# A change to a kernel

A Trainium2 kernel in Tile. Each change is traced through the code before it is run; then its result is given, and at the end why.

## The inputs

From the reference program:

~~~python
D_MODEL = 1024
BATCH = 1
SEQ = 128
DEPTH = 2
DEC_BATCH = 1
DEC_SEQ = 512
PAST_LEN = 128
GRID_W = 64
HEAD_DIM = 64
N_HEADS_A = 16
N_KV_A = 4
WINDOW = 128
BLOCK = 128
N_HEADS_B = 16
WIN_R = 8
WIN_C = 16
D_FF = 2816
CONV_W = 3
ROPE_BASE = 10000.0
EPS = 1e-6
SCALE = HEAD_DIM ** -0.5
N_A = (DEPTH + 1) // 2
N_B = DEPTH // 2
kernel_name = 'hybrid_prefix_diffusion_step'
_drawn_inputs = setup_inputs
def setup_inputs(seed: int = 0) -> dict:
    key = jax.random.key(seed)
    ks = jax.random.split(key, 26)
    f32 = jnp.float32
    def nrm(k, shape, scale):
        return jax.random.normal(k, shape, f32) * scale
    qkv_a = (N_HEADS_A + 2 * N_KV_A) * HEAD_DIM
    qkv_b = 3 * N_HEADS_B * HEAD_DIM
    return {
        'x_prompt': nrm(ks[0], (BATCH, SEQ, D_MODEL), 1.0),
        'x_sample': nrm(ks[1], (DEC_BATCH, DEC_SEQ, D_MODEL), 1.0),
        'cache_k_a': nrm(ks[2], (DEC_BATCH, N_A, PAST_LEN, N_KV_A, HEAD_DIM), 1.0),
        'cache_v_a': nrm(ks[3], (DEC_BATCH, N_A, PAST_LEN, N_KV_A, HEAD_DIM), 1.0),
        'cache_k_b': nrm(ks[4], (DEC_BATCH, N_B, PAST_LEN, N_HEADS_B, HEAD_DIM), 1.0),
        'cache_v_b': nrm(ks[5], (DEC_BATCH, N_B, PAST_LEN, N_HEADS_B, HEAD_DIM), 1.0),
        'c': nrm(ks[6], (DEC_BATCH, D_MODEL), 1.0),
        'c_ctx': nrm(ks[7], (D_MODEL,), 1.0),
        'norm_attn_w': 1.0 + nrm(ks[8], (DEPTH, D_MODEL), 0.05),
        'norm_ffn_w': 1.0 + nrm(ks[9], (DEPTH, D_MODEL), 0.05),
        'w_ada': nrm(ks[10], (DEPTH, D_MODEL, 6 * D_MODEL), D_MODEL ** -0.5),
        'b_ada': nrm(ks[11], (DEPTH, 6 * D_MODEL), 0.02),
        'w_qkv_a': nrm(ks[12], (N_A, D_MODEL, qkv_a), D_MODEL ** -0.5),
        'q_norm_a': 1.0 + nrm(ks[13], (N_A, HEAD_DIM), 0.05),
        'k_norm_a': 1.0 + nrm(ks[14], (N_A, HEAD_DIM), 0.05),
        'sink_a': nrm(ks[15], (N_A, N_HEADS_A), 0.5),
        'w_o_a': nrm(ks[16], (N_A, N_HEADS_A * HEAD_DIM, D_MODEL), (N_HEADS_A * HEAD_DIM) ** -0.5),
        'w_qkv_b': nrm(ks[17], (N_B, D_MODEL, qkv_b), D_MODEL ** -0.5),
        'q_norm_b': 1.0 + nrm(ks[18], (N_B, HEAD_DIM), 0.05),
        'k_norm_b': 1.0 + nrm(ks[19], (N_B, HEAD_DIM), 0.05),
        'rpb_b': nrm(ks[20], (N_B, N_HEADS_B, 2 * WIN_R - 1, 2 * WIN_C - 1), 0.5),
        'w_o_b': nrm(ks[21], (N_B, N_HEADS_B * HEAD_DIM, D_MODEL), (N_HEADS_B * HEAD_DIM) ** -0.5),
        'w_up': nrm(ks[22], (DEPTH, D_MODEL, 2 * D_FF), D_MODEL ** -0.5),
        'conv_w': nrm(ks[23], (DEPTH, CONV_W, 2 * D_FF), 0.5),
        'conv_b': nrm(ks[24], (DEPTH, 2 * D_FF), 0.02),
        'w_down': nrm(ks[25], (DEPTH, D_FF, D_MODEL), D_FF ** -0.5),
    }
def setup_inputs(seed=0):
    import zlib
    import numpy as np
    out = dict(_drawn_inputs(seed))
    spreads = {}
    factors = {'q_norm_a': 8.0, 'sink_a': 64.0, 'q_norm_b': 8.0, 'conv_b': 4.026}
    for name, (base, spread) in spreads.items():
        noise = np.random.default_rng([zlib.crc32(name.encode()), seed]).standard_normal(out[name].shape)
        drawn = base * np.exp(spread * noise) if base else spread * noise
        out[name] = __import__('jax').numpy.asarray(drawn.astype(out[name].dtype))
    for name, factor in factors.items():
        out[name] = (out[name] * factor).astype(out[name].dtype)
    return out
~~~

## The kernel

This version passes the check below. Parts that the changes do not touch are left out, as marked.

~~~python
from contextlib import ExitStack
from itertools import chain
import numpy as np
import concourse.bass as bass
import concourse.tile as tile
from concourse import bass_utils, mybir
from concourse.masks import make_identity
F32 = mybir.dt.float32
F32R = mybir.dt.float32r
AF = mybir.ActivationFunctionType
OP = mybir.AluOpType
AX = mybir.AxisListType
PSUM = bass.MemoryType.PSUM
DRAM = bass.MemoryType.DRAM
P = 128
D = 1024
NS = 512
T = 640
NT = 5
HD = 64
NF = 22
EPS = 1e-6
NEG = -1.0e30
TU = 47
PAT = {"A0": "QQQQQQQQATT", "A1": "QQAQAQQAQQTQT", "A2": "QQAQAQQAQQTQT", "A3": "QSQQQASQQSTQSQATA", "AT": "VSOVSOVSOVSOVOVO" "TVSOVSOTVSOVSOVOVO" "VSOVSOVSOVSOVO" "OOOVOV",
       "a0": "QSSQQVVVSASVQVQTVQQQTQ", "a1": "SSQVVQQAVSVQSQQVQTVQQT", "a2": "SSQQVVAQSVQQSVVQTQVQQT",
       "a3": "QVSSQQQAVSVVSVQVQQQTQT", "a4": "SSQQVVQSSQVAVQVVQTQQTQ",
# ... lines 28 to 34 stand in the diff
class Trunk:
# ... lines 36 to 42 stand in the diff
        if space is not None:
            kw["space"] = space
        if space is not DRAM:
            kw["reuse_waits"] = "tile"
        if side is not None:
            kw["side"] = side
        return ctx.enter_context(self.tc.tile_pool(**kw))
    def setup(self):
        nc, I = self.nc, self.I
        cp = self.cp = self.pool(self.top, "const")
# ... lines 53 to 60 left out
        self.ident = cp.tile([P, P], F32, name="ident")
        make_identity(nc, self.ident)
        self.identr = cp.tile([P, P], F32R, name="identr")
        nc.vector.tensor_copy(self.identr, self.ident)
        self.normw = cp.tile([P, 2, 2, 8], F32, name="normw")
        nc.sync.dma_start(self.normw, I["normw"])
        self.bcol = cp.tile([P, 2, 48], F32, name="bcol")
        nc.sync.dma_start(self.bcol, I["bcol"])
# ... lines 69 to 80 stand in the diff
        self.act_pin = ld
    def dep(self, ins, on):
        self.tc.add_manual_dep(
            ins.ins, on.ins.name,
            mybir.DependencyInfo(mybir.DependencyClass.NoSync, mybir.DependencyReason.DATA),
            reason="order")
    def dma(self, out, in_):
        i = self.nc.sync.dma_start(out, in_)
        if self.dma_chain:
            self.tc.keep_in_program_order(i)
        return i
    def mm(self, out, lhsT, rhs, start, stop):
        i = self.nc.tensor.matmul(out, lhsT, rhs, start=start, stop=stop)
        if self.chain:
            self.tc.keep_in_program_order(i)
        return i
    def tr(self, out, in_, idn):
        i = self.nc.tensor.transpose(out, in_, idn)
        if self.chain:
            self.tc.keep_in_program_order(i)
        return i
# ... lines 102 to 113 stand in the diff
        return hi, lo
    def ada_dve(self, l, n):
        nc, ad = self.nc, self.adp
        acc = ad.tile([P, 2, 512], F32, name="adacc", tag="adst", bufs=4)
        for i in range(4):
            st = ad.tile([P, 2, 512], F32, name="adst", tag="adst", bufs=4)
            nc.sync.dma_start(st, self.I["wada"][l, n, i])
            for k in range(2):
                kc = 2 * i + k
                for j in range(2):
                    col = self.cT[:, kc, j:j + 1]
                    if kc == 0:
                        ins = nc.vector.tensor_scalar(acc[:, j], st[:, k], col, None, op0=OP.mult)
# ... lines 127 to 145 stand in the diff
        return st
    def ada_ahead(self, l, blocks, ahead):
        q = []
        for n in blocks:
            for i in range(4):
                q.append(self.ada_tile(self.adp, l, n, i))
                if len(q) > ahead:
                    yield q.pop(0)
        yield from q
    def ada_pe(self, l, n):
        nc, ad = self.nc, self.adp
        row = ad.tile([2, 512], F32, name="adrow", tag="adrow", bufs=1)
# ... lines 158 to 167 left out
        self.ada_done(l, n, row)
        yield
    def ada_done(self, l, n, row):
        nc = self.nc
        if (n // 2) % 3 == 2:
            br = self.adp.tile([2, 512], F32, name="brow", tag="brow", bufs=1)
            nc.sync.dma_start(br, self.I["b_ada"][l, n * 512:n * 512 + 512].partition_broadcast(2))
            nc.vector.tensor_tensor(br, row, br, OP.add)
            nc.sync.dma_start(self.gd[l, n // 6, :, (n % 2) * 512:(n % 2) * 512 + 512], br)
        else:
# ... lines 178 to 186 stand in the diff
            for i in range(4):
                w = self.ada_tile(pool, 0, n, i, "load", 13)
                for q in range(2):
                    self.mm(ps[0:2], self.cT[:, 2 * i + q], w[:, q], start=(i == 0 and q == 0), stop=(i == 3 and q == 1))
                if i == 3:
                    row = self.adp.tile([2, 512], F32, name="adrow", tag="adrow", bufs=1)
                    self.nc.vector.tensor_copy(row, ps[0:2])
                yield
            self.ada_done(0, n, row)
    def first_pre(self, x, t, xT, pool):
        nc = self.nc
        xn = pool.tile([P, D], F32, name="xn", tag="xn", bufs=2)
        ss = self.sm.tile([P, 1], F32, name="nss", tag="nss")
        nc.scalar.activation(xn, x, AF.Square, accum_out=ss)
        nc.vector.tensor_scalar(xn, x, self.rsqrt(ss, 1, D), None, op0=OP.mult)
# ... lines 202 to 210 left out
    def first_post(self, xT, hT, h, a, b, lo_eng, pin=False):
        nc = self.nc
        A = self.abA[(0, 0)]
        for lo, hi, j in ((a, min(b, NS), 0), (max(a, NS), b, 1)):
# ... lines 215 to 225 left out
    def ada_scale(self, l, s, a=0, b=8):
        if a == 0:
            self.abA[(l, s)] = self.cp.tile([P, 2, 8], F32, name=f"abA{l}{s}")
        o = s * 24 + 8
        for j in range(2):
            self.nc.vector.scalar_tensor_tensor(self.abA[(l, s)][:, j, a:b], self.mcol[l][:, j, o + a:o + b], 1.0,
                                                self.normw[:, l, s, a:b], op0=OP.add, op1=OP.mult)
    def load_gate(self, l, s):
        g = self.xp.tile([P, 2, D], F32, name=f"gate{l}{s}", tag="gate", bufs=1)
# ... lines 235 to 239 left out
        for _ in self.rsqrt_steps(ss, n, d, out):
# ... lines 241 to 261 left out
    def new_hT(self, nm):
        return [[self.ap.tile([P, 4, T], F32R, name=f"{nm}_{p}{h}", tag="act") for h in range(2)] for p in range(2)]
    def norm_stat(self, x, pool):
        nc = self.nc
        xn = pool.tile([P, D], F32, name="xn", tag="xn", bufs=self.xn_bufs)
        ss = self.sm.tile([P, 1], F32, name="nss", tag="nss")
        nc.scalar.activation(xn, x, AF.Square, accum_out=ss)
        nc.vector.tensor_scalar(xn, x, self.rsqrt(ss, 1, D), None, op0=OP.mult)
        return xn
    def norm_tr(self, xn, t, perm=False, dn=False):
        if dn:
            ps = [self.psp.tile([P, 4, P], F32, name="ps_nt", tag="dn", bufs=2) for _ in range(2)]
        else:
            ps = self.psp.tile([P, 8, P], F32, name="ps_nt", tag="up", bufs=3)
            ps = ps[:, 0:4], ps[:, 4:8]
        idn = self.perm if (perm and t < 4) else self.ident
# ... lines 278 to 287 stand in the diff
            for c in range(4 * h, 4 * h + 4):
                sc, sh = A[:, j, c:c + 1], self.mcol[l][:, j, o + c:o + c + 1]
                if h == 0:
                    nc.vector.tensor_scalar(tt[:, c], ps[h][:, c % 4], sc, sh, op0=OP.mult, op1=OP.add)
                else:
                    nc.scalar.activation(tt[:, c], ps[h][:, c % 4], AF.Identity, scale=sc, bias=sh)
            src = tt[:, 4 * h:4 * h + 4]
            if perm and t < 4:
                dst = [hT[p][h][:, :, 0:NS].rearrange("p k (q r) -> p k q r", r=8)[:, :, :, 2 * t:2 * t + 2]
                       for p in range(2)]
                src = src.rearrange("p k (q r) -> p k q r", r=2)
            else:
                dst = [hT[p][h][:, :, t * P:(t + 1) * P] for p in range(2)]
# ... lines 301 to 315 stand in the diff
            wh, wl = W[c // 2]
            k = c % 2
            self.mm3(o, hT[0][c // 4][:, c % 4, sl], hT[1][c // 4][:, c % 4, sl],
                     wh[:, k * 384:(k + 1) * 384], wl[:, k * 384:(k + 1) * 384], c == 0, c == 7)
            if c == 7:
                post(ps)
            yield
    def load_group(self, name, g, W=None, t=None):
        which = range(4) if t is None else {0: (0,), 1: (1,), 4: (2, 3)}[t]
        return (W or []) + [self.load_w(self.I[name][g, i], 768, self.wp) for i in which]
    def split_oT(self, of, by_token):
        nc = self.nc
        hi = self.ap.tile([P, 4, T], F32R, name="oh", tag="act")
        lo = self.ap.tile([P, 4, T], F32R, name="ol", tag="act")
# ... lines 330 to 334 left out
    def load_o(self, name, part):
        src = self.I[name][part]
# ... lines 337 to 339 left out
    def o_product(self, ps, hl, W, t):
        hi, lo = hl
        sl = slice(t * P, (t + 1) * P)
# ... lines 343 to 348 left out
    def o_first(self, l, wo, of, xsrc, xdst):
# ... lines 350 to 352 left out
        W = self.load_o(wo, 0)
# ... lines 354 to 369 left out
    def x_update(self, ps, x, t, h, gate, pool_add=True):
        nc = self.nc
        j = 1 if t == 4 else 0
        sl = slice(h * 512, (h + 1) * 512)
        tmp = self.xp.tile([P, 512], F32, name="xtmp", tag="xtmp", bufs=2)
        nc.vector.tensor_tensor(tmp, ps, gate[:, j, sl], OP.mult)
        (nc.gpsimd if pool_add else nc.vector).tensor_tensor(x[:, sl], x[:, sl], tmp, OP.add)
    def proj_part(self, hl, W, xs, t, gate):
        hi, lo = hl
        n = len(W)
        sl = slice(t * P, (t + 1) * P)
        for h in range(2):
            ps = self.psp.tile([P, 512], F32, name="ps_dn", tag="dn", bufs=2)
            cs = slice(h * 512, (h + 1) * 512)
# ... lines 384 to 387 left out
    def a_setup(self, pin=False):
        nc, I, mp = self.nc, self.I, self.mp
# ... lines 390 to 393 left out
        cs = mp.tile([P, 2, 512], F32, name="pexp", tag="pexp", bufs=self.pexp_bufs)
        cs = cs[:, 0].rearrange("p (v t d) -> p v t d", v=2, t=4)
# ... lines 396 to 405 left out
        nc.sync.dma_start(self.kva[:, 0], I["cka"])
        nc.sync.dma_start(self.kva[:, 1], I["cva"])
        self.rope = {}
        for i, nm in enumerate("qk"):
            for v in range(2):
                tb = mp.tile([P, 4, HD], F32, name=f"rope{nm}{v}")
                r = nc.vector.tensor_tensor(tb, cs[:, v], wr[:, i, v][:, None, :].to_broadcast([P, 4, HD]), OP.mult)
                if pin:
# ... lines 414 to 422 stand in the diff
        st = {}
        st["kT"] = mp.tile([P, 2, 768], F32R, name="kTa", tag="kTa", bufs=2)
        st["v"] = mp.tile([P, 6, P], F32R, name="va", tag="va", bufs=2)
        st["q"], st["d"] = {}, {}
        self.split_v(st["v"][:, 5], self.kva[:, 1, g], nc.gpsimd)
        st["c"] = self.a_ksplit(self.kva[:, 0, g])
        return st
    def a_ksplit(self, src):
# ... lines 431 to 437 left out
        ps = self.psp.tile([P, 512], F32, name="ps_tr", tag="tr", bufs=1)
# ... lines 439 to 442 left out
    def a_place(self, st, t):
# ... lines 444 to 448 left out
        pt = self.psp.tile([P, 512], F32, name="ps_tr", tag="tr", bufs=1)
# ... lines 450 to 506 left out
        nm = self.sm.tile([P, 4], F32, name="anm", tag="anm")
# ... lines 508 to 580 left out
    def b_setup(self):
        nc, I, mp = self.nc, self.I, self.mp
        self.qTr = self.ap.tile([P, 2, 2, T], F32R, name="qTr", tag="act")
        self.hsb = self.ap.tile([P, NT, 3, P], F32R, name="hsb", tag="act")
        self.ring = 0
        self.maskB = mp.tile([P, 3, 2, P], F32, name="maskB")
        nc.sync.dma_start(self.maskB, I["maskB"])
        wr = mp.tile([P, 2, HD], F32, name="wrowB")
        nc.sync.dma_start(wr, I["wrowB"].partition_broadcast(P))
        nc.vector.tensor_scalar(wr[:, 0], wr[:, 0], -HD ** -0.5, None, op0=OP.mult)
        self.wB = mp.tile([P, 2, 2, HD], F32, name="wB")
        for i in range(2):
            nc.vector.tensor_copy(self.wB[:, i], wr[:, i][:, None, :].to_broadcast([P, 2, HD]))
        self.bv = mp.tile([P, 9, P], F32, name="bv")
# ... lines 595 to 614 stand in the diff
        sq = ps[:, 0:256]
        nc.scalar.activation(sq, sq, AF.Square)
        for e in range(2):
            self.split_v(st["v"][e][:, t], ps[:, 256 + e * HD:256 + (e + 1) * HD])
        if t == 4:
            vo = self.sm.tile([P, 2, HD], F32, name="kvo", tag="kvo", bufs=1)
            nc.scalar.activation(vo, ps[:, 256:384].rearrange("p (h d) -> p h d", d=HD), AF.Copy)
        ss = self.sm.tile([P, 8], F32, name="ssa", tag="ssa")
        nc.vector.tensor_reduce(out=ss[:, 0:4], in_=sq.rearrange("p (h d) -> p h d", d=HD), axis=AX.X, op=OP.add)
        r = self.rsqrt(ss[:, 0:4], 4, HD)
        nc.gpsimd.tensor_tensor(y, y, r[:, :, None].to_broadcast([P, 4, HD]), OP.mult)
        if t == 4:
            nc.sync.dma_start(self.O["out_4_dram"][0, 0, :, 2 * G:2 * G + 2], st["y"][:, 4, 2:4])
            nc.sync.dma_start(self.O["out_5_dram"][0, 0, :, 2 * G:2 * G + 2], vo)
    def b_head(self, st, e):
        nc, mp = self.nc, self.mp
# ... lines 631 to 644 stand in the diff
        hd["qT"], hd["kT"], hd["ready"], hd["blocks"] = qT, kT, False, 0
        hd["ph"] = mp.tile([P, 13, P], F32R, name="phb", tag="phb", bufs=self.ptb_bufs)
# ... lines 647 to 652 stand in the diff
            else:
                for i in range(3):
                    self.tr(ps[:, i * P:(i + 1) * P].bitcast(F32R), hs[:, t, i], self.identr)
            k = ps[:, 256:384]
            q = ps[:, 0:256].rearrange("p (a d) -> p a d", a=2)
            if t in (0, 1, 2):
                o = (2 * t + 1) * 64
                nc.scalar.activation(qT[:, :, o:o + P], q, AF.Copy)
            elif t == 3:
                nc.scalar.activation(qT[:, :, 448:512], q[:, :, 0:64], AF.Copy)
# ... lines 663 to 675 left out
    B_WIN = {0: (0, 0, (0, 1, 2)), 1: (1, 6, (0, 2, 1)), 2: (3, 6, (0, 2, 1)), 3: (5, 3, (0, 1, 2))}
    BV = ((0, 2, 1, 0), (6, 9, 2, 1), (3, 5, 1, 2))
    def b_bias(self, h, w):
        if w == 0:
            self.base = self.mp.tile([P, 256], F32, name="bbase", tag="bbase", bufs=1)
# ... lines 681 to 684 left out
    def b_score(self, st, i):
# ... lines 686 to 688 left out
        ps = self.psp.tile([P, 512], F32, name="ps_s", tag="s", bufs=2)
        m = self.sm.tile([P, 1], F32, name="bm", tag="bm")
        l = self.sm.tile([P, 1], F32, name="bl", tag="bl")
        if i < 4:
            u0, b0, order = self.B_WIN[i]
# ... lines 694 to 724 left out
    def b_out(self, head, sts, of):
        nc = self.nc
        G, e = head // 2, head % 2
        st = sts[G]["h"][e]
# ... lines 729 to 744 left out
        src = po.rearrange("p (c r) -> p c r", r=8)
# ... lines 746 to 755 left out
    def up(self, hT, W, out):
        ps = self.psp.tile([P, 1024], F32, name="ps_up", tag="up", bufs=3)
        out.append(ps[:, 192:832])
        w = 1024 if len(W) == 1 else 768
        for h in range(2):
            o = ps[:, 192 + h * 320:512 + h * 320]
            sl = slice(h * 320, (h + 1) * 320)
            for c in range(8):
                wh, wl = W[c * P // w]
                ws = slice(c * P % w, c * P % w + P)
                hh, hl = hT[0][c // 4][:, c % 4, sl], hT[1][c // 4][:, c % 4, sl]
                mm = self.mm
                mm(o, wh[:, ws], hh, start=(c == 0), stop=False)
                mm(o, wh[:, ws], hl, start=False, stop=False)
                mm(o, wl[:, ws], hh, start=False, stop=(c == 7))
            yield
    def conv(self, u, f, pool):
        nc = self.nc
        z = pool.tile([P, T], F32, name="z", tag="z", bufs=self.z_bufs)
        w = self.convc[:, f]
        nc.scalar.activation(z, u, AF.Identity, scale=w[:, 1:2], bias=w[:, 3:4])
        for a, b in ((0, NS), (NS, T)):
# ... lines 778 to 784 stand in the diff
        for gi, n in enumerate(groups):
            gh = self.ap.tile([P, 4, T], F32R, name="gh", tag="act")
            gl = self.ap.tile([P, 4, T], F32R, name="gl", tag="act")
            for k in range(n):
                zz = []
                for ff in (f + k, f + k + NF):
                    if first:
# ... lines 792 to 801 stand in the diff
                nc.gpsimd.tensor_tensor(gl[:, k], zz[0], _f(gh[:, k]), OP.subtract)
            last = gi == len(groups) - 1
            if last:
                self.pin_exp(silu)
            W = [self.load_w(self.I["wdown"][l, f + k], 1024, self.wp) for k in range(n)]
# ... lines 807 to 818 stand in the diff
    with ExitStack() as top:
        k = Trunk(nc, tc, I, O, top)
        k.setup()
        adactx = top.enter_context(ExitStack())
        k.adp = k.pool(adactx, "ada")
        xin = [I["x"][t * P:(t + 1) * P] for t in range(NT)]
        if STOP == "B":
            hT = k.new_hT("hB")
            for a in hT[0] + hT[1]:
                nc.vector.memset(_f(a), 0.0)
# ... lines 829 to 835 stand in the diff
        cw = top.enter_context(ExitStack())
        k.wp = k.pool(cw, "wa")
        k.psp = k.pool(c2, "psa", space=PSUM)
        k.tag1, k.tag1_bufs = "tr", 1
        k.chain = k.dma_chain = True
        hT = k.new_hT("hA")
        with ExitStack() as c1:
            sp = k.pool(c1, "start", side="right")
            xT = [k.ap.tile([P, 4, T], F32, name=f"xT{h}", tag="act") for h in range(2)]
            xt, W, sts = [], [], []
            xs_at = {1: 0, 2: 1, 3: 2, 4: 3, 5: 4}
            pre_at = {4: 0, 5: 1, 6: 2, 7: 3, 8: 4}
            for i, _ in enumerate(k.ada_first(sp, (0, 2, 1, 3))):
                if i in xs_at:
                    xt.append(sp.tile([P, D], F32, name="x0", tag="load", bufs=13))
# ... lines 851 to 860 left out
                if i == 14:
                    q0 = k.qkv(hT, W, 0, lambda ps: k.a_post(sts[0], 0, 0, ps))
# ... lines 863 to 868 left out
        with c2:
# ... lines 870 to 875 left out
            steps = ada_queue(k, 0, range(4, 10), k.ada_pe)
# ... lines 877 to 879 left out
            for n in range(21):
# ... lines 881 to 886 left out
                if n in (4, 14):
                    ofs.append(k.ap.tile([P, 4, T], F32, name="of", tag="act"))
                gens = {"T": place, "S": iter(()), "V": iter(()), "Q": iter(()), "A": steps}
# ... lines 890 to 910 left out
                if g < 3 and t in (0, 1, 4):
                    Wn = k.load_group("wqa", g + 1, Wn if t else None, t)
                if t == 4 and g < 3:
                    W = Wn
            k.chain = False
            for _ in steps:
                pass
            k.ada_scale(0, 1)
            if STOP == "A":
# ... lines 920 to 942 stand in the diff
            def score(u):
                st, e, i = sts[u // 10], u // 5 % 2, u % 5
                scs[u] = k.b_score(st["h"][e], i)
                if i in (1, 3, 4) and u < 75:
                    k.b_bias(u // 5 + 1, (1, 3, 4).index(i))
                yield
            def pt(u):
                k.b_pt(sts[u // 10]["h"][u // 5 % 2], u % 5, *scs.pop(u))
# ... lines 951 to 963 stand in the diff
                for u in (base - 2, base - 1):
                    if 0 <= u < 80 and u % 5 == 4:
                        outs = chain(outs, k.b_out(u // 5, sts, ofs[u // 40]))
# ... lines 967 to 973 stand in the diff
                        outs = chain(outs, k.b_out(n, sts, ofs[1]))
                    gens["S"] = chain(*(score(u) for u in range(base + 2, 80)))
                    gens["P"] = chain(*(pt(u) for u in range(base, 80)))
                    gens["V"] = outs
                    gens["O"] = k.o_first(1, "wob", ofs[0], k.xd[1], k.xd[2])
                    run(gens, PAT["BT"])
                if G < 7 and t in (0, 1, 4):
                    Wn = k.load_group("wqb", G + 1, Wn if t else None, t)
                if t == 4:
                    W = Wn
# ... lines 984 to 987 left out
def run(gens, order, only=""):
    for c in order:
        next(gens[c], None)
    for c, g in gens.items():
        if c not in only and c != "A":
            for _ in g:
                pass
def ada_queue(k, l, blocks, how):
    for n in blocks:
        yield from how(l, n)
def finish_layer(k, l, wo, of, xsrc, cw):
    nc = k.nc
    with ExitStack() as c:
        k.xp = k.pool(c, f"x{l}", side="right")
# ... lines 1002 to 1008 stand in the diff
            pm = k.perm = k.cp.tile([P, P], F32, name="perm")
            dv = pm.rearrange("p (h c r) -> p h c r", h=8, r=2)
            sv = k.ident.rearrange("p (r h c) -> p h c r", r=2, h=8)
            nc.vector.tensor_copy(dv[:, 0:7], sv[:, 1:8])
            nc.vector.tensor_copy(dv[:, 7], sv[:, 0])
        xs = []
        for t in range(NT):
            x = k.xp.tile([P, D], F32, name="x", tag="x", bufs=5)
            nc.sync.dma_start(x, xsrc[t])
            xs.append(x)
        hl = k.split_oT(of, l == 0)
        W = k.load_o(wo, 1)
        hT = k.new_hT(f"hF{l}")
# ... lines 1022 to 1031 stand in the diff
                pass
            k.x_update(ps, xs[t], t, h, k.gateo, pool_add=False)
            if h == 1:
                xns[t] = k.norm_stat(xs[t], k.fp)
        first = [], [], []
        ups = []
        ust = k.ap.tile([P, 4 * T], F32, name="ust", tag="act")
        for c_ in ORD.split():
# ... lines 1040 to 1042 left out
            elif c_[0] == "w":
                src = k.I["wup"][l, (0, NF, 1)[i]]
                stage = ust[:, 768 * i:768 * i + 768], (ust[:, 2304:2560] if i == 0 else None)
                ups.append(k.up(hT, [k.load_w(src[:, a:b], b - a, k.wp, None, s)
                                     for a, b, s in ((0, 768, stage[0]), (768, 1024, stage[1]))], first[i]))
            elif c_[0] == "u":
                next(ups[i])
            else:
                product(int(c_[0]), i)
# ... lines 1052 to 1057 stand in the diff
        first = list(first)
        k.chain = False
        if l == 0:
            steps = ada_queue_l0(k)
# ... lines 1062 to 1088 stand in the diff
_OUTS = [(1, 128, 1024), (1, 512, 1024), (1, 1, 128, 4, 64), (1, 1, 128, 4, 64), (1, 1, 128, 16, 64), (1, 1, 128, 16, 64)]
def layout(i):
    a = {k: np.asarray(v) for k, v in i.items()}
# ... lines 1092 to 1096 left out
    o["bcol"] = a["b_ada"].reshape(2, 48, P).transpose(2, 0, 1)
# ... lines 1098 to 1132 left out
    kc = (np.arange(256) // 8)[None, :] - 8
# ... lines 1134 to 1136 left out
        cs = np.clip(cq - 8, 0, 48)
# ... lines 1138 to 1143 left out
    arrays, I, O = {}, {}, {}
    for name, a in layout(inputs).items():
        arrays[f"in_{name}_dram"] = a
        I[name] = nc.dram_tensor(f"in_{name}_dram", a.shape, mybir.dt.from_np(a.dtype), kind="ExternalInput").ap()
    for i, shape in enumerate(_OUTS):
        n = f"out_{i}_dram"
        O[n] = nc.dram_tensor(n, shape, F32, kind="ExternalOutput").ap()
# ... lines 1151 to 1154 left out
~~~

## The check

Each version is built for the chip and then run in the instruction-level simulator with its race detector on. The run must end, and the outputs must be finite and agree with the reference within bounds. A version can fail by a data race, a semaphore race, a deadlock, NaN or inf, wrong values, a read of memory that it has not written, or a refusal by the build. The simulator fills memory that was never written with NaN and refuses most reads of bytes that still belong to an earlier tile. Tile gives a tile its slot at its first write; tiles of one tag take their slots in the order in which the code first writes them, while other ready work may be reordered; a deadlock over slots is found when the kernel is built. The race detector takes semaphore waits and drains, with what follows from them, as order. Queue order serves between TensorE's matmuls and transposes, except in the row-tile case below; on another engine it does not order a compute instruction's write after an earlier compute instruction's read, whatever the distance. It also counts as data races, when nothing orders them, two engines on one PSUM bank and 32-partition quadrant, reads included; two matmuls from different row tiles of one tiling mode into one bank and quadrant; and two Pool instructions in which different Q7 cores both read or both write the same 16 partitions, the cores being counted from each operand's start partition. A wait on an engine's compute instruction covers its earlier compute instructions. Most reads of SBUF or PSUM bytes last written under another tensor's name are refused, padding included.

## Change 1, to the kernel above

~~~diff
--- before.py
+++ after.py
@@ -28,7 +28,9 @@
        "b0": "QSVPQSQHPQVVQQQQ", "b1": "QSQPHPSQQVVQHQQHV", "b2": "QSHPQVSQHPVQHQQVQ",
        "b3": "HHQSVVHSQVQQPQHQPQ", "b4": "SHPQQQVSPQVQHVQQH", "BT": "SPOSPOVSPOVSPOVSPOVSPOV" "HPOHPOHOHOHOHOHOOO" "SOHVSOPHVSPOHVSPOHVSPOHHH" "SPOVSPOVSPOVSPOVSPO" "POOVOVOVOV"}
 STOP = None
-SKP = [0, 0, 1, 1, 1, 2, 2, 1]
+LAG = 18
+LT = (4, 0, 1, 2, 3)
+SKP = [0, 0, 1, 1, 2, 2, 2, 1]
 ORD = "00 10 20 01 11 21 n0 30 n1 40 w0 n2 31 41 w1 u0 n3d w2 u1 n4d u2 u0 u1 u2"
 def _f(ap):
     return ap.bitcast(F32)
@@ -36,7 +38,7 @@
     def __init__(self, nc, tc, I, O, ctx):
         self.nc, self.tc, self.I, self.O = nc, tc, I, O
         self.top = ctx
-        self.act_pin = None
+        self.act_pin = self.q_next = None
         self.chain = self.dma_chain = False
     def pool(self, ctx, name, bufs=1, space=None, side=None):
         kw = dict(name=name, bufs=bufs)
@@ -69,12 +71,10 @@
         self.mcol = [cp.tile([P, 2, 48], F32, name=f"mcol{l}") for l in range(2)]
         self.abA = {}
         self.gd = self.dp.tile([2, 2, 2, D], F32, name="gd")
-        e = cp.tile([P, 4], F32, name="e01f")
+        self.e01 = e = cp.tile([P, 2, 2], F32, name="e01")
         nc.vector.memset(e, 0.0)
-        for j in range(0, 4, 3):
-            nc.vector.memset(e[:, j:j + 1], 1.0)
-        self.e01 = cp.tile([P, 2, 2], F32R, name="e01")
-        nc.vector.tensor_copy(self.e01.rearrange("p a b -> p (a b)"), e)
+        for j in range(2):
+            nc.vector.memset(e[:, j, j:j + 1], 1.0)
     def pin_exp(self, after):
         ld = self.nc.scalar.preload_act_table_set("natural_log_exp_and_others")
         self.dep(ld, after)
@@ -102,12 +102,15 @@
     def load_w(self, src, n, pool, lo_eng=None, stage=None):
         nc = self.nc
         size = self.w_size
+        if isinstance(pool, tuple):
+            hi, lo = pool
+        else:
+            hi, lo = (pool.tile([P, size], F32R, name=nm, tag=nm, bufs=self.w_bufs)[:, 0:n] for nm in ("whi", "wlo"))
         if isinstance(stage, bass.AP):
             st = stage
         else:
             sp, tag, bufs = stage or (pool, "wst", self.wst_bufs)
             st = sp.tile([P, size], F32, name="wst", tag=tag, bufs=bufs)[:, 0:n]
-        hi, lo = (pool.tile([P, size], F32R, name=nm, tag=nm, bufs=self.w_bufs)[:, 0:n] for nm in ("whi", "wlo"))
         self.dma(st, src)
         nc.scalar.activation(hi, st, AF.Copy)
         (lo_eng or nc.gpsimd).tensor_tensor(lo, st, _f(hi), OP.subtract)
@@ -127,19 +130,19 @@
                     else:
                         ins = nc.vector.scalar_tensor_tensor(acc[:, j], st[:, k], col, acc[:, j], op0=OP.mult, op1=OP.add)
                     self.tc.keep_in_program_order(ins)
-            if i < 3:
-                yield
-        hi = ad.tile([P, 2, 512], F32R, name="adhi", tag="adst", bufs=4)
-        lo = ad.tile([P, 2, 512], F32R, name="adlo", tag="adst", bufs=4)
-        nc.scalar.activation(hi, acc, AF.Copy)
-        nc.gpsimd.tensor_tensor(lo, acc, _f(hi), OP.subtract)
+            yield
         ps = self.ps1("ps_ada")
-        for q, (j, a) in enumerate(((0, hi), (0, lo), (1, hi), (1, lo))):
-            self.mm(ps[0:2], self.e01[:, j], a[:, j], start=(q == 0), stop=(q == 3))
-        row = ad.tile([2, 512], F32, name="adrow", tag="adrow", bufs=1)
-        nc.vector.tensor_copy(row, ps[0:2])
-        self.ada_done(l, n, row)
-        yield
+        if (n // 2) % 3 == 2:
+            for j in range(2):
+                self.mm(ps[0:2], self.e01[:, j], acc[:, j], start=(j == 0), stop=(j == 1))
+            row = ad.tile([2, 512], F32, name="adrow", tag="adrow", bufs=1)
+            nc.vector.tensor_copy(row, ps[0:2])
+            self.ada_done(l, n, row)
+        else:
+            for m in range(4):
+                for j in range(2):
+                    self.mm(ps[:, 2 * m + j:2 * m + j + 1], acc[:, j, m * P:(m + 1) * P], self.e01[:, 0, 0:1], True, True)
+            self.ada_cols(l, n, ps)
     def ada_tile(self, pool, l, n, i, tag="adst", bufs=4):
         st = pool.tile([P, 2, 512], F32, name="adst", tag=tag, bufs=bufs)
         self.dma(st, self.I["wada"][l, n, i])
@@ -178,9 +181,11 @@
             pt = self.ps1("ps_ada")
             for m in range(4):
                 self.tr(pt[:, 2 * m:2 * m + 2], row[:, m * P:(m + 1) * P], self.ident[0:2, 0:2])
-            nc.vector.tensor_tensor(self.mcol[l][:, :, 4 * n:4 * n + 4],
-                                    pt[:, 0:8].rearrange("p (m j) -> p j m", j=2),
-                                    self.bcol[:, l, 4 * n:4 * n + 4][:, None, :].to_broadcast([P, 2, 4]), OP.add)
+            self.ada_cols(l, n, pt)
+    def ada_cols(self, l, n, ps):
+        self.nc.vector.tensor_tensor(self.mcol[l][:, :, 4 * n:4 * n + 4],
+                                     ps[:, 0:8].rearrange("p (m j) -> p j m", j=2),
+                                     self.bcol[:, l, 4 * n:4 * n + 4][:, None, :].to_broadcast([P, 2, 4]), OP.add)
     def ada_first(self, pool, order):
         for n in order:
             ps = self.psp.tile([P, 512], F32, name="ps_row", tag="mm", bufs=2)
@@ -278,10 +283,10 @@
         for c in range(8):
             self.tr(ps[c // 4][:, c % 4], xn[:, c * P:(c + 1) * P], idn)
         return ps
-    def norm_post(self, ps, l, s, t, hT, pool, perm=False):
+    def norm_post(self, ps, xn, l, s, t, hT, perm=False):
         nc = self.nc
         j = 1 if t == 4 else 0
-        tt = pool.tile([P, 8, P], F32, name="tt", tag="tt")
+        tt = xn.rearrange("p (c q) -> p c q", c=8)
         A = self.abA[(l, s)]
         o = s * 24
         for h in range(2):
@@ -301,15 +306,16 @@
             nc.scalar.activation(dst[0], src, AF.Copy)
             nc.gpsimd.tensor_tensor(dst[1], src, _f(dst[0]), OP.subtract)
     def norm_chunk(self, x, l, s, t, hT, pool, perm=False):
-        ps = self.norm_tr(self.norm_stat(x, pool), t, perm)
-        self.norm_post(ps, l, s, t, hT, pool, perm)
+        xn = self.norm_stat(x, pool)
+        self.norm_post(self.norm_tr(xn, t, perm), xn, l, s, t, hT, perm)
     def mm3(self, out, lh, ll, rh, rl, first, last):
         mm = self.mm
         mm(out, lh, rh, first, False)
         mm(out, lh, rl, False, False)
         mm(out, ll, rh, False, last)
-    def qkv(self, hT, W, t, post):
-        ps = self.psp.tile([P, 512], F32, name="ps_mm", tag="mm", bufs=2)
+    def qkv(self, hT, W, t, post, ps=None):
+        if ps is None:
+            ps = self.psp.tile([P, 512], F32, name="ps_mm", tag="mm", bufs=2)
         o = ps[:, 0:384]
         sl = slice(t * P, (t + 1) * P)
         for c in range(8):
@@ -414,9 +420,11 @@
                     self.tc.keep_in_program_order(r)
                 self.rope[nm, v] = tb
     KPOS_A = {0: 0, 1: 128, 5: 256, 2: 384, 3: 512, 4: 640}
-    def split_v(self, v, src, eng=None):
-        nc = self.nc
-        nc.scalar.activation(v[:, 0:HD], src, AF.Copy)
+    def split_v(self, v, src, eng=None, pin=False):
+        nc = self.nc
+        i = nc.scalar.activation(v[:, 0:HD], src, AF.Copy)
+        if pin:
+            self.tc.keep_in_program_order(i)
         (eng or nc.vector).tensor_tensor(v[:, HD:P], src, _f(v[:, 0:HD]), OP.subtract)
     def a_begin(self, g):
         nc, mp = self.nc, self.mp
@@ -595,20 +603,21 @@
         nc.gpsimd.memset(self.bv, 0.0)
     def b_begin(self, G):
         nc, mp, I = self.nc, self.mp, self.I
-        st = {"h": [None, None]}
+        st = {"h": [None, None], "n": 0}
         st["y"] = mp.tile([P, NT, 4, HD], F32, name="yb", tag="yb", bufs=2)
         st["v"] = [mp.tile([P, 6, P], F32R, name="vb", tag="vb", bufs=self.vb_bufs) for _ in range(2)]
         st["kvc"] = kvc = mp.tile([P, 2, 2, HD], F32, name="kvc", tag="kvc", bufs=1)
         nc.sync.dma_start(kvc[:, 0], I["ckb"][:, 2 * G:2 * G + 2])
         nc.sync.dma_start(kvc[:, 1], I["cvb"][:, 2 * G:2 * G + 2])
         st["kc"] = kc = mp.tile([P, 2, 2, HD], F32R, name="kcb", tag="kcb", bufs=2)
-        nc.scalar.activation(kc[:, :, 0], kvc[:, 0], AF.Copy)
+        self.tc.keep_in_program_order(nc.scalar.activation(kc[:, :, 0], kvc[:, 0], AF.Copy))
         nc.gpsimd.tensor_tensor(kc[:, :, 1], kvc[:, 0], _f(kc[:, :, 0]), OP.subtract)
         for e in range(2):
-            self.split_v(st["v"][e][:, 5], kvc[:, 1, e], nc.gpsimd)
+            self.split_v(st["v"][e][:, 5], kvc[:, 1, e], nc.gpsimd, pin=True)
         return st
     def b_post(self, st, G, t, ps):
         nc, mp = self.nc, self.mp
+        st["n"] += 1
         y = st["y"][:, t]
         nc.vector.tensor_tensor(y, ps[:, 0:256].rearrange("p (h d) -> p h d", d=HD),
                                 self.wB.rearrange("p a b d -> p (a b) d"), OP.mult)
@@ -631,14 +640,17 @@
         st["h"][e] = hd = {"v": st["v"][e]}
         y = st["y"]
         hs = self.hsb
-        yq = y[:, :, e][:, :, None, :].to_broadcast([P, NT, 2, HD])
-        yk = y[:, :, 2 + e]
-        q0 = hs[:, :, 0].rearrange("p t (a d) -> p t a d", a=2)
-        q1 = hs[:, :, 1].rearrange("p t (a d) -> p t a d", a=2)
-        nc.scalar.activation(q0, yq, AF.Copy)
-        nc.scalar.activation(hs[:, :, 2, 0:HD], yk, AF.Copy)
-        nc.gpsimd.tensor_tensor(q1, yq, _f(q0), OP.subtract)
-        nc.gpsimd.tensor_tensor(hs[:, :, 2, HD:P], yk, _f(hs[:, :, 2, 0:HD]), OP.subtract)
+        def split(a, b):
+            assert st["n"] >= b
+            n = b - a
+            yq = y[:, a:b, e][:, :, None, :].to_broadcast([P, n, 2, HD])
+            yk = y[:, a:b, 2 + e]
+            q0, q1 = (hs[:, a:b, i].rearrange("p t (a d) -> p t a d", a=2) for i in range(2))
+            nc.scalar.activation(q0, yq, AF.Copy)
+            nc.scalar.activation(hs[:, a:b, 2, 0:HD], yk, AF.Copy)
+            nc.gpsimd.tensor_tensor(q1, yq, _f(q0), OP.subtract)
+            nc.gpsimd.tensor_tensor(hs[:, a:b, 2, HD:P], yk, _f(hs[:, a:b, 2, 0:HD]), OP.subtract)
+        split(0, 4)
         qT = self.qTr[:, self.ring % 2]
         self.ring += 1
         kT = mp.tile([P, 9, P], F32R, name="kTb", tag="kTb", bufs=2)
@@ -647,6 +659,8 @@
         hd["pl"] = mp.tile([P, 13, P], F32R, name="plb", tag="plb", bufs=self.ptb_bufs)
         yield
         for t in (5, 3, 0, 1, 2, 4):
+            if t == 2:
+                split(4, 5)
             ps = self.psp.tile([P, 512], F32, name="ps_tr", tag="tr", bufs=1)
             if t == 5:
                 self.tr(ps[:, 256:384].bitcast(F32R), st["kc"][:, e].rearrange("p a d -> p (a d)"), self.identr)
@@ -778,7 +792,7 @@
             nc.vector.scalar_tensor_tensor(z[:, a + 1:b], u[:, a:b - 1], w[:, 0:1], z[:, a + 1:b], op0=OP.mult, op1=OP.add)
             nc.vector.scalar_tensor_tensor(z[:, a:b - 1], u[:, a + 1:b], w[:, 2:3], z[:, a:b - 1], op0=OP.mult, op1=OP.add)
         return z
-    def ffn(self, l, hT, xs, groups, first, after):
+    def ffn(self, l, hT, xs, groups, first, ahead, after):
         nc, fp = self.nc, self.fp
         gate = None
         f = 0
@@ -792,10 +806,11 @@
                         u = first.pop(0)
                     else:
                         u = []
-                        for _ in self.up(hT, [self.load_w(self.I["wup"][l, ff], 1024, self.wp)], u):
+                        w = ahead.pop(0) if ahead else self.load_w(self.I["wup"][l, ff], 1024, self.wp)
+                        for _ in self.up(hT, [w], u):
                             pass
                     zz.append(self.conv(u[0], ff, fp))
-                    after("up", gi, k)
+                    after("up")
                 silu = nc.scalar.activation(zz[0], zz[0], AF.Silu)
                 nc.vector.tensor_tensor(zz[0], zz[0], zz[1], OP.mult)
                 nc.scalar.activation(gh[:, k], zz[0], AF.Copy)
@@ -807,12 +822,13 @@
             f += n
             if gate is None:
                 gate = self.load_gate(l, 1)
+            if last:
+                after("last", (gh, gl), W, gate)
+                continue
             for t in range(NT):
                 for h in self.proj_part((gh, gl), W, xs, t, gate):
-                    if last:
-                        after("x", t, h)
-                    elif t == 2 and h == 0:
-                        after("up", gi, 0)
+                    if t == 2 and h == 0:
+                        after("up")
     def ps1(self, name):
         return self.psp.tile([P, 512], F32, name=name, tag=self.tag1, bufs=self.tag1_bufs)
 def body(nc, tc, I, O):
@@ -829,7 +845,7 @@
             for r in range(24):
                 k.b_scratch(r)
             adactx.close()
-            mixer_b(nc, k, tc, top, hT)
+            mixer_b(nc, k, tc, top, hT, [])
             return
         c2 = top.enter_context(ExitStack())
         k.wst_bufs, k.w_bufs, k.w_size = 2, 6, 768
@@ -920,23 +936,30 @@
                 return
         finish_layer(k, 0, "woa", ofs[1], k.xd[0], cw)
         adactx.close()
-        mixer_b(nc, k, tc, top, k.hT_next)
-def mixer_b(nc, k, tc, top, hT):
+        mixer_b(nc, k, tc, top, k.hT_next, k.W_next)
+def mixer_b(nc, k, tc, top, hT, W):
         I = k.I
         with ExitStack() as c2:
             k.wst_bufs, k.w_bufs, k.w_size = 2, 6, 768
             cw = top.enter_context(ExitStack())
             k.wp = k.pool(cw, "wb")
             k.mp = k.pool(c2, "mixb", side="right")
+            k.vb_bufs, k.ptb_bufs, k.peb_bufs = 6, 2, 3
+            for i in range(len(W), 4):
+                W.append(k.load_w(I["wqb"][0, i], 768, k.wp))
+            k.b_setup()
+            ofs, sts, sc = [], [], None
+            k.chain = True
+            if k.q_next is not None:
+                k.st_next = k.b_begin(0)
+                sts.append(k.st_next)
+                for _ in k.q_next:
+                    pass
+                k.psf.close()
             k.psp = k.pool(c2, "psb", space=PSUM)
             k.tag1, k.tag1_bufs = "tr", 1
-            k.vb_bufs, k.ptb_bufs, k.peb_bufs = 6, 2, 3
-            W = k.load_group("wqb", 0)
-            k.b_setup()
             for w in range(3):
                 k.b_bias(0, w)
-            ofs, sts, sc = [], [], None
-            k.chain = True
             heads = iter(())
             outs = iter(())
             scs = {}
@@ -951,13 +974,13 @@
                 yield
             for s in range(41):
                 G, t = s // 5, s % 5
-                if t == 0 and G < 8:
+                if t == 0 and len(sts) <= G < 8:
                     sts.append(k.b_begin(G))
-                if t == 0 and 0 < G < 9:
-                    heads = chain(heads, k.b_head(sts[G - 1], 0), k.b_head(sts[G - 1], 1))
+                if t == 4 and G < 8:
+                    heads = chain(heads, k.b_head(sts[G], 0), k.b_head(sts[G], 1))
                 if s in (9, 29):
                     ofs.append(k.ap.tile([P, 4, T], F32, name="of", tag="act"))
-                base = 2 * s - 18
+                base = 2 * s - LAG
                 gens = {"H": heads, "Q": iter(())}
                 gens["S"] = chain(*(score(u) for u in (base + 2, base + 3) if 0 <= u < 80))
                 gens["P"] = chain(*(pt(u) for u in (base, base + 1) if 0 <= u < 80))
@@ -967,7 +990,8 @@
                 gens["V"] = outs
                 if G < 8:
                     st = sts[G]
-                    gens["Q"] = k.qkv(hT, W, t, lambda ps: k.b_post(st, G, t, ps))
+                    if s != 4 or k.q_next is None:
+                        gens["Q"] = k.qkv(hT, W, t, lambda ps: k.b_post(st, G, t, ps))
                     run(gens, PAT[f"b{t}"], only="HV")
                 else:
                     for n in (12, 13, 14, 15):
@@ -1002,7 +1026,8 @@
         k.fp = k.pool(c, f"ffn{l}", side="right")
         if l == 1:
             k.adp = k.pool(c, "ada2", side="right")
-        k.psp = k.pool(c, f"psf{l}", space=PSUM)
+        k.psf = ExitStack()
+        k.psp = k.pool(k.psf, f"psf{l}", space=PSUM)
         k.tag1, k.tag1_bufs = "dn", 2
         k.z_bufs = 4
         if l == 0:
@@ -1022,10 +1047,11 @@
         k.convc = k.fp.tile([P, 44, 4], F32, name="convc")
         nc.sync.dma_start(k.convc, k.I["conv"][l])
         k.chain = True
-        k.xn_bufs = 2
+        k.xn_bufs = 3
         xns = {}
         def norm(t, where):
-            k.norm_post(k.norm_tr(xns.pop(t), t, dn=where == "d"), l, 1, t, hT, k.fp)
+            xn = xns.pop(t)
+            k.norm_post(k.norm_tr(xn, t, dn=where == "d"), xn, l, 1, t, hT)
         def product(t, h):
             ps = k.psp.tile([P, 512], F32, name="ps_dn", tag="dn", bufs=2)
             for _ in k.o_product(ps, hl, W[h], t):
@@ -1052,6 +1078,12 @@
         for u in ups:
             for _ in u:
                 pass
+        ust = k.ap.tile([P, 4 * T], F32, name="ust", tag="act")
+        ahead = []
+        for i in range(2):
+            wx = k.ap.tile([P, 4 * T], F32R, name="wx", tag="act")
+            ahead.append(k.load_w(k.I["wup"][l, (NF + 1, 2)[i]], 1024, (wx[:, 0:1024], wx[:, 1024:2048]), None,
+                                  ust[:, 1024 * i:1024 * i + 1024]))
         cw.close()
         k.wst_bufs, k.w_bufs, k.w_size = 2, 5, 1024
         k.wp = k.pool(c, f"wf{l}")
@@ -1062,27 +1094,70 @@
         else:
             steps = ada_queue(k, 1, range(10, 12), k.ada_dve)
         SK = list(SKP)
-        def after(kind, a, b):
+        def after(kind, *args):
             if kind == "up":
                 for _ in range(SK.pop(0) if SK else 1):
                     next(steps, None)
-            elif l == 0:
-                if b == 1:
-                    if a == 0:
-                        for _ in steps:
-                            pass
-                        k.ada_scale(1, 0)
-                        k.ada_scale(1, 1)
-                        k.hT_next = k.new_hT("hB")
-                    nc.sync.dma_start(k.xd[1][a], xs[a])
-                    k.norm_chunk(xs[a], 1, 0, a, k.hT_next, k.fp, perm=True)
             else:
-                sl = slice(b * 512, (b + 1) * 512)
-                if a < 4:
-                    nc.sync.dma_start(k.O["out_1_dram"][0, a * P:(a + 1) * P, sl], xs[a][:, sl])
-                else:
-                    nc.sync.dma_start(k.O["out_0_dram"][0, :, sl], xs[a][:, sl])
-        k.ffn(l, hT, xs, (4, 4, 4, 4, 4, 2), first, after)
+                last(*args)
+        def last(g, W, gate):
+            for _ in steps:
+                pass
+            if l == 0:
+                k.ada_scale(1, 0)
+                k.ada_scale(1, 1)
+                k.hT_next = k.new_hT("hB")
+                wx = [k.ap.tile([P, 4 * T], F32R, name="wxb", tag="act") for _ in range(2)]
+                at = [w[:, i * 768:(i + 1) * 768] for w in wx for i in range(3)]
+                k.W_next = [k.load_w(k.I["wqb"][0, i], 768, tuple(at[2 * i:2 * i + 2]), None,
+                                     k.adp.tile([P, 1024], F32, name="wxs", tag="adst", bufs=4)[:, 0:768])
+                            for i in range(3)]
+            k.chain = True
+            bank = {}
+            def part(t, h, ks):
+                sl, cs = slice(t * P, (t + 1) * P), slice(h * 512, (h + 1) * 512)
+                for i in ks:
+                    k.mm3(bank[t, h], g[0][:, i, sl], g[1][:, i, sl], W[i][0][:, cs], W[i][1][:, cs], i == 0, i == 3)
+            def done(t, h):
+                k.x_update(bank.pop((t, h)), xs[t], t, h, gate, pool_add=False)
+                if l == 1:
+                    sl = slice(h * 512, (h + 1) * 512)
+                    o = k.O["out_1_dram"][0, t * P:(t + 1) * P, sl] if t < 4 else k.O["out_0_dram"][0, :, sl]
+                    nc.sync.dma_start(o, xs[t][:, sl])
+                elif h == 1:
+                    nc.sync.dma_start(k.xd[1][t], xs[t])
+                    xns[t] = k.norm_stat(xs[t], k.fp)
+            def norm_b(t):
+                xn = xns.pop(t)
+                k.norm_post(k.norm_tr(xn, t, True), xn, 1, 0, t, k.hT_next, True)
+            up = k.psp.tile([P, 2, 512], F32, name="ps_dn", tag="up", bufs=3)
+            order = LT
+            for i, t in enumerate(order[:2]):
+                for h in range(2):
+                    bank[t, h] = up[:, h] if i == 0 else k.psp.tile([P, 512], F32, name="ps_dn", tag="dn", bufs=2)
+                    part(t, h, range(3))
+            for t in order[:2]:
+                for h in range(2):
+                    part(t, h, (3,))
+                    done(t, h)
+            for i, t in enumerate(order[2:]):
+                for h in range(2):
+                    bank[t, h] = k.psp.tile([P, 512], F32, name="ps_dn", tag="dn", bufs=2)
+                    part(t, h, range(4))
+                    done(t, h)
+                    if h == 0 and l == 0:
+                        norm_b(order[i])
+            if l == 0:
+                norm_b(order[3])
+                k.q_next = k.qkv(k.hT_next, k.W_next, order[0], lambda ps: k.b_post(k.st_next, 0, order[0], ps),
+                                 k.psp.tile([P, 512], F32, name="ps_mm", tag="dn", bufs=2))
+                for _ in range(6):
+                    next(k.q_next)
+                norm_b(order[4])
+            k.chain = False
+        k.ffn(l, hT, xs, (4, 4, 2, 4, 4, 4), first, ahead, after)
+        if l == 1:
+            k.psf.close()
 def ada_queue_l0(k):
     yield from ada_queue(k, 0, range(10, 12), k.ada_dve)
     yield from ada_queue(k, 1, range(0, 10), k.ada_dve)
~~~

### Trace

1. Hunks in order.
 - `LAG = 18`, `LT`, and `SKP` sum 8 to 9.
 - `q_next`.
 - `e01` becomes F32 [P,2,2].
 - `load_w` accepts an (hi, lo) pair.
 - `ada_dve` yields four times and then multiplies F32. Shift/scale blocks form N=1 columns, through `ada_cols`.
 - `norm_post` writes into `xn`; `tt` goes.
 - `qkv` accepts a bank.
 - `split_v`/`b_begin` are pinned, and `st["n"]` counts posts.
 - `b_head` splits tokens 0-3, then 4.
 - `ffn`: `ahead` weights, and a "last" callback.
 - `mixer_b` finishes `q_next` in the old PSUM pool; heads start at `t == 4` of their own group.
 - `finish_layer`: `psf` has its own stack, `ust`/`wx`/`wxb` use tag "act", and the last projection is rewritten. Group order is 4,4,2,4,4,4.

2. `e01` and the columns. `memset(e[:, j, j:j+1], 1.0)` makes `e01[:,0]` = (1,0) and `e01[:,1]` = (0,1). For gates, out[2,512] sums acc over partitions into row j, with both operands F32. For columns, lhsT is [128,128], rhs is all ones [128,1], and column 2m+j gets the sum. Each is a group of its own; by the Trainium skill `first_mm` clears bits, not data, so the other columns in the bank survive. `ada_cols` reads columns 0-7, all written. Sound.

3. Is the gate in `gd` before `load_gate(l, 1)`? A block's tail now runs on its fifth `next`. Group 0 makes eight "up" calls worth 9 steps: block 10 uses steps 1-4, its tail opens step 5, block 11 uses steps 5-8, and its tail is in step 9. Both are written before `load_gate`. The ninth step in SKP is what closes this.

4. `ahead`. `first` supplies f = 0, 22, 1. The next two are 23 and 2, equal to `(NF + 1, 2)`. Each `wx` holds 2×1024 of 2560 columns, and hi and lo are written before the matmuls read. Right order.

5. "act" slots. The passing mixer B holds hB 4, qTr, hsb and two `of`, so at least 8 exist. In the ffn: hF 4, ust, wx 2, gh make 8, and gl can take ust, which is dead after both loads. In `last`: gh, gl, wxb 2, hB 4 make 8, with hF dead since no up remains. In mixer B: hB 4, wxb 2, qTr, hsb make 8; `of` at s=9 takes wxb, dead after group 0. No cycle is found here.

6. `q_next`. Six `next` calls run c = 0..5, touching `W[0..2]`, which exist. `mixer_b` appends `W[3]` to the same list, sets `k.st_next`, then drains c = 6, 7 and the post. Only after that does `k.psf.close()` run. Token 4 of group 0 is skipped at s = 4. The six slices of 768 fit in two tiles of 2560. Closed.

7. The last projection. The "up" tile has two 512-column halves, thus two banks, and `dn` gives two more. Four groups therefore sit in four banks, each with start at i == 0 and stop at i == 3. Later tiles reuse `dn` after `x_update`. Every xn is popped once. No fault seen.

8. `b_head` asserts. At `t == 4`, tokens 0-3 of the group have been posted (`run` drains Q), so n = 4 satisfies `split(0, 4)`. For `split(4, 5)`, H must be counted. Patterns b0..b4 hold 1, 3, 3, 4, 3 H: 14, that is 7 per head (one bare yield plus six for the token loop, and BT has 7+7 as well). The loop's own yield is in lines left out; the counts fit one per token. Starting at b4: split, t=5, t=3; b0: t=0; b1: t=1, t=2, t=4. `split(4, 5)` falls in b1 of the next group, n = 5. The assert holds.

9. With heads one step earlier, does a new head overwrite one still being scored? Group G+1 begins at s = 5G+9. Its head 2G+2 shares the qTr half and, through `tag="kTb", bufs=2`, the kT slot of head 2G. Scores at s are units 2s-16 and 2s-15, as `base = 2 * s - LAG` and LAG is 18. At s = 5G+9 they are 10G+2 and 10G+3. Unit 10G+4, the last of head 2G, is scored at s = 5G+10.
 With G = 0: head 2 starts at s = 9, and unit 4 of head 0 is scored at s = 10.

10. Run s = 9 by b4, `SHPQQQVSPQVQHVQQH`. H at place 2 is the split. H at place 13 is t=5: a transpose of the cached K into `ps_tr` columns 256:384, whose evacuation goes into the new head's kT, its first write. H at place 17 is t=3. Then s = 10, b0: `QS...`, whose S is unit 4.
 For qTr, t=3 visibly writes columns 448:512, while the prompt query of unit 4 lies in t=4's part, written only in b1. That half can survive.
 For kT there is no such partial escape: a slot is given whole. Heads 0 and 1 hold both slots, and head 0's kT is released only after its last reader, the score of unit 4. The score body past line 694 is left out, but the only tiles in the head dictionary are qT, kT, v, ph and pl, and token 4's key transpose has no other printed home.

11. Can reordering rescue it? `k.chain = True`, so `mm` and `tr` keep program order on TensorE. The t=5 evacuation waits for head 0's kT slot. `ps_tr` has `bufs=1`, so the t=3 transposes wait for that evacuation. The score of unit 4 follows them in the kept order, and the kT slot waits for that score. The cycle is closed: kT slot, score, t=3 transpose, `ps_tr`, kT slot.

12. Check against the old timing: heads of group 1 began at s = 10 in b0, `QSVPQSQH`, both scores (units 4 and 5) before the first H. That order kept two kT slots sufficient. For the odd head the new timing holds: it begins at s = 12 in b2, `QSHPQVSQH`, units 8 and 9 scored before its t=5 step. Only even heads from 2 on are caught.

13. Weighing: the other new accesses close. The kT cycle follows from printed constants (LAG 18, two kT slots, one `tr` bank, kept PE order) and does not depend on timing; it rests on the hidden lines only for where the keys are stored and one yield per token. Slots are settled when the kernel is built, so the forecast is a slot deadlock there, at the third head of mixer B.

Verdict before the run: it deadlocks (chance of passing: 13 in 100).

### Result

The version deadlocked.

~~~text
DeadlockException: Deadlock detected!
Tile kTb_9197 (needed by I-9241, InstTensorCopy from kernel.py::684) is waiting for a slot of tag 'kTb' (without tag= or offset=, a tile's tag is its name) of pool 'mixb' (bufs=2); all of that tag's slots are held by kTb_8854, kTb_9031.
Tile bbase_9665 (needed by I-9666, InstDMACopy from kernel.py::695) is waiting for a slot of tag 'bbase' (without tag= or offset=, a tile's tag is its name) of pool 'mixb' (bufs=1); all of that tag's slots are held by bbase_9412.
Tile ps_tr_9249 (needed by I-9250, InstMatmult from kernel.py::98) is waiting for a slot of tag 'tr' of pool 'psb' (bufs=1); all of that tag's slots are held by ps_tr_9239.
Tile kvc_10413 (needed by I-10414, InstDMACopy from kernel.py::610) is waiting for a slot of tag 'kvc' (without tag= or offset=, a tile's tag is its name) of pool 'mixb' (bufs=1); all of that tag's slots are held by kvc_9853.
Tile whi_9498 (needed by I-9502, InstActivation from kernel.py::115) is waiting for a slot of tag 'whi' (without tag= or offset=, a tile's tag is its name) of pool 'wb' (bufs=6); all of that tag's slots are held by whi_8874, whi_8944, whi_9017, whi_9283, whi_9289, whi_9392.
Tile wst_9846 (needed by I-9847, InstDMACopy from kernel.py::88) is waiting for a slot of tag 'wst' (without tag= or offset=, a tile's tag is its name) of pool 'wb' (bufs=2); all of that tag's slots are held by wst_9500, wst_9840.
If the tiles on a line above must be live at the same time, raise bufs= for their tag or give some of them another tag.
  line 1226, in kernel: with tile.TileContext(nc) as tc:
~~~

## Trying a fix

Step 11 found this cycle. kTb_9197 waits, both slots held by kTb_8854 and kTb_9031; ps_tr_9249 waits behind ps_tr_9239. The early head start sets it off. A repair must put the last two H of b4 after both S of b0.

~~~diff
--- before.py
+++ after.py
@@ -26,6 +26,6 @@
        "a0": "QSSQQVVVSASVQVQTVQQQTQ", "a1": "SSQVVQQAVSVQSQQVQTVQQT", "a2": "SSQQVVAQSVQQSVVQTQVQQT",
        "a3": "QVSSQQQAVSVVSVQVQQQTQT", "a4": "SSQQVVQSSQVAVQVVQTQQTQ",
-       "b0": "QSVPQSQHPQVVQQQQ", "b1": "QSQPHPSQQVVQHQQHV", "b2": "QSHPQVSQHPVQHQQVQ",
-       "b3": "HHQSVVHSQVQQPQHQPQ", "b4": "SHPQQQVSPQVQHVQQH", "BT": "SPOSPOVSPOVSPOVSPOVSPOV" "HPOHPOHOHOHOHOHOOO" "SOHVSOPHVSPOHVSPOHVSPOHHH" "SPOVSPOVSPOVSPOVSPO" "POOVOVOVOV"}
+       "b0": "QSVPQSQHPQHVVQQHQQ", "b1": "QSQPHPSQQVVQHQQHV", "b2": "QSHPQVSQHPVQHQQVQ",
+       "b3": "HHQSVVHSQVQQPQHQPQ", "b4": "SHPQQQVSPQVQVQQ", "BT": "SPOSPOVSPOVSPOVSPOVSPOV" "HPOHPOHOHOHOHOHOOO" "SOHVSOPHVSPOHVSPOHVSPOHHH" "SPOVSPOVSPOVSPOVSPO" "POOVOVOVOV"}
 STOP = None
 LAG = 18
~~~

Head 2 now first writes kT in b0, after unit 4 is scored, so two slots serve. The head still ends in b1; odd heads are unmoved. After s = 39, 13 H steps remain for BT's 14 places, and unit 69 precedes them. No space is added. The risks are a second fault in the act slots or in the rewritten last projection, which the build stopped short of checking, and the likely one yield per token. Chance of passing: 77 in 100.

The patched version passed the check.

The run confirms the new H placement; the patched version was not run on a chip. The patch cures the fault, and keeps the split at `t == 4` but gives up the overlap of the t=5 and t=3 steps with b4. The cause's "must put the last two H of b4 after both S of b0" is too strong: unit 4 is the first S of b0, and of the two scores the kT write waits only for this one. Neither pattern change was tested alone.

## Why change 1 failed

The deciding rule, that a tile waits for a free slot of its tag, comes from the message and the code. Before the change, `if t == 0 and 0 < G < 9:` with `sts[G - 1]` started group 1's heads at s = 10, where `QSVPQSQH` scores units 4 and 5 before the first H, so two kT slots served.

On a chip. The build stops while the instructions are being ordered, so no program exists and nothing reaches a chip.

The trace in hindsight. The forecast was right. Steps 9 to 11 decided it, and they hold. Recounted: in `SHPQQQVSPQVQHVQQH` the three H stand at places 2, 13 and 17, and the b0 to b4 patterns hold 1, 3, 3, 4 and 3 H, 14 in all; the patched version's hold 3, 3, 3, 4 and 1, again 14. The kT writes and the score's reads were in left-out lines, as was the loop's yield; the message settles that the kT slots were held. In step 8, "n = 4" is wrong for group 0, whose token 4 was already posted through `q_next`: n is 5 there, and the assert holds all the same. For the check, the patched version settles the doubts on `wx`, `ahead`, `q_next` and the last projection, which it keeps.

To carry over. When a software-pipelined producer is started earlier, count for each of its tags whether, at the new tile's first write, fewer than `bufs` earlier tiles still have a reader written later. A reader written later deadlocks the build only where it in turn waits for that write, as here through the single-slot PSUM tag and the kept TensorE order.
